# A change to a kernel

A Trainium2 kernel in Tile. Each change is traced through the code before it is run; then its result is given, and at the end why.

## The inputs

From the reference program:

~~~python
D_MODEL = 1024
BATCH = 1
SEQ = 256
DEPTH = 2
HEAD_DIM = 64
ROPE_THETA = 10000.0
NORM_EPS = 1e-6
NEG_INF = -1e30
D_FF = 4 * D_MODEL
Q_BLOCK = 128
MAX_POS_OFFSET = 4096
MLA_HEADS = 8
MLA_Q_RANK = 384
MLA_KV_RANK = 256
MLA_NOPE = 64
MLA_ROPE = 32
MLA_V = 64
DIL_CONFIGS = ((128, 1), (512, 4), (2048, 16))
DIL_GROUPS = len(DIL_CONFIGS)
DIL_HEADS = 4
DIFF_HEADS = 4
DIFF_DIM = 64
MOBA_HEADS = 8
MOBA_BLOCK = 256
MOBA_TOPK = 3
MOBA_Q_CHUNK = 32
N_EVEN = (DEPTH + 1) // 2
N_ODD = DEPTH // 2
EVEN_IN = MLA_Q_RANK + MLA_KV_RANK + MLA_ROPE + 3 * DIL_GROUPS * DIL_HEADS * HEAD_DIM
EVEN_OUT = MLA_HEADS * MLA_V + DIL_HEADS * HEAD_DIM
ODD_IN = 3 * DIFF_HEADS * 2 * DIFF_DIM + 3 * MOBA_HEADS * HEAD_DIM
ODD_OUT = DIFF_HEADS * 2 * DIFF_DIM + MOBA_HEADS * HEAD_DIM
GRID_W = 64
CTX_LEN = 256
N_EVEN_2 = (DEPTH + 1) // 2
N_ODD_2 = DEPTH // 2
C_HYENA = D_MODEL // 2
C_NA = D_MODEL - C_HYENA
NA_HEAD_DIM = 32
NA_HEADS = C_NA // NA_HEAD_DIM
NA_WIN_R = 8
def setup_inputs(seed=0):
    out = dict(first_inputs(seed))
    for name, value in second_inputs(seed + 1).items():
        if name != "x":
            out[name + "_2"] = value
    return out
def setup_inputs(seed=0):
    import zlib
    import numpy as np
    out = dict(_drawn_inputs(seed))
    spreads = {}
    factors = {'mla_q_lat_norm': 3.303,
     'mla_q_norm': 2.969,
     'mla_k_norm': 2.714,
     'dil_q_norm': 4.504,
     'dil_k_norm': 3.349,
     'diff_k_norm': 4.126,
     'moba_q_norm': 3.867,
     'moba_k_norm': 4.651,
     'hy_short_b_2': 2.991,
     'hy_f_freq_2': 4.273,
     'na_rpb_2': 8.479,
     'final_g_2': 8.3,
     'b_router_2': 2.951}
    for name, (base, spread) in spreads.items():
        noise = np.random.default_rng([zlib.crc32(name.encode()), seed]).standard_normal(out[name].shape)
        drawn = base * np.exp(spread * noise) if base else spread * noise
        out[name] = __import__('jax').numpy.asarray(drawn.astype(out[name].dtype))
    for name, factor in factors.items():
        out[name] = (out[name] * factor).astype(out[name].dtype)
    return out
~~~

## The kernel

This version passes the check below. Parts that the changes do not touch are left out, as marked.

~~~python
import math
from contextlib import ExitStack, closing
from functools import partial
from itertools import chain
import numpy as np
import concourse.bass as bass
import concourse.tile as tile
from concourse import mybir
F32 = mybir.dt.float32
F32R = mybir.dt.float32r
BF = mybir.dt.bfloat16
I32 = mybir.dt.int32
# ... lines 13 to 16 left out
D = 1024
# ... lines 18 to 21 left out
SUB = 1024
NE = 8
# ... lines 24 to 34 left out
def packed(w, width, mode):
    out = []
    for m in w:
        K, N = m.shape
        m = m.reshape(K // 128, 128, N)
        for c0 in range(0, N, width):
            c = m[:, :, c0:c0 + width]
            if mode == "k":
                per = 2 * max(1, SUB // c.shape[2])
# ... lines 44 to 47 left out
def packed_ada(w):
    out = []
    for m in w:
        for p in range(6):
            b = m[:, p * D:(p + 1) * D]
            out.append((b if p in (2, 5) else b.T).reshape(4, 2, 128, D).transpose(0, 2, 1, 3).ravel())
# ... lines 54 to 72 left out
    ph = 2 * np.pi * ((n[:, None] * n[None, :]) % 256) / 256
# ... lines 74 to 84 left out
def brow(ap, off, n, parts=128):
    return bass.AP(tensor=ap.tensor, offset=ap.offset + off, ap=[[0, parts], [1, n]])
def dram(ap, off, dims):
    return bass.AP(tensor=ap.tensor, offset=ap.offset + off, ap=dims)
# ... lines 89 to 91 left out
def lagged(*lists):
    out = []
    n = len(lists[0])
    for i in range(n + len(lists) - 1):
        for s, l in enumerate(lists):
# ... lines 97 to 108 left out
class Chunk:
    def __init__(self, key, src, nk, cols, mode):
        self.key, self.src, self.nk, self.cols, self.mode = key, src, nk, cols, mode
        self.raw, self.parts = {}, {}
        if mode == "k":
            self.per = max(1, SUB // cols)
# ... lines 115 to 123 left out
        self.held = False
        self.raw = {}
class Net:
    def __init__(self, ctx, tc, I, C, out, probe=None, stop=None):
        self.ctx, self.tc, self.nc = ctx, tc, tc.nc
        self.I, self.C, self.out = I, C, out
# ... lines 130 to 133 left out
        self.room, self.pools = [], 0
# ... lines 135 to 141 left out
    def order(self, i, name="w"):
        self.tc.stamp_issue_order_token(i.ins, name)
# ... lines 144 to 146 left out
    def setup_stream(self, groups):
        self.seq, self.keys, self.held = [], {}, set()
        for main, side, *late in groups:
# ... lines 150 to 152 left out
            if late:
                late[1] = [it.key for it, _ in m].index(late[1])
                h = len(self.seq) + late[1] + len(s) - late[0]
                self.held |= set(range(h, h + late[0]))
            self.seq += spread(m, s, *late)
        self.pos = 0
# ... lines 159 to 162 left out
    def fetch(self, it, j):
        self.room.append(self.room.pop(0))
        raw = self.room[-1]()
        j0, j1 = j, min(j + 2, it.n)
        if isinstance(it, Ada):
            v = raw.rearrange("p (k c) -> p k c", k=2)
            self.order(self.nc.sync.dma_start(raw, dram(it.src[0], it.src[1] + j * 128 * D, [[2 * SUB, 128], [1, 2 * SUB]])))
# ... lines 170 to 176 left out
            k0, k1, c0, c1 = 0, it.nk, j0 * 128, j1 * 128
            o = 128 * it.nk * c0
        m = (k1 - k0) * (c1 - c0)
        self.order(self.nc.sync.dma_start(raw[:, :m], dram(it.src[0], it.src[1] + o, [[m, 128], [1, m]])))
        v = raw[:, :m].rearrange("p (k c) -> p k c", k=k1 - k0)
        for i in range(j0, j1):
            if it.mode == "k":
                it.raw[i] = v[:, i * it.per - k0:min(k1, (i + 1) * it.per) - k0, :]
            else:
                it.raw[i] = v[:, :, i * 128 - c0:(i + 1) * 128 - c0]
    def widen(self, n, at=0, side="left"):
        pool = self.ctx.enter_context(self.tc.tile_pool(name="raw%d" % self.pools, bufs=n, side=side, reuse_waits="tile"))
        self.pools += 1
        self.room[at:at] = n * [lambda: pool.tile([128, 2 * SUB], F32, name="rawm")]
    def pump(self, upto):
        while self.done < min(upto, len(self.seq)):
            it, j = self.seq[self.done]
            self.done += 1
            if j % 2 == 0:
                self.fetch(it, j)
            src = it.raw.pop(j)
            if isinstance(it, Ada):
                self.ada_part(it, j, src)
                continue
            self.flush(AGE)
            _, nk, nc_ = src.shape
            hi = self.ws.tile([128, SUB], F32R, name="whi", tag="whi")
            lo = self.ws.tile([128, SUB], F32R, name="wlo", tag="wlo")
# ... lines 205 to 214 left out
    def w(self, key, kb, c0, n, ahead=None):
# ... lines 216 to 219 left out
        while not (self.seq[self.pos][0] is it and self.seq[self.pos][1] == j):
            self.pos += 1
            assert self.pos < len(self.seq), key
        p = self.pos + 1
# ... lines 224 to 233 left out
    def ada_part(self, it, j, src):
        nc = self.nc
        if not it.row:
            if j == 0:
                it.acc = [self.sm.tile([128, 8], F32, name="msum", tag="msum") for _ in it.runs]
            for r, (vec, (dst, bias, plus)) in enumerate(it.runs):
                acc = it.acc[r]
                out = src if r == len(it.runs) - 1 else self.new_acc()
                self.order(nc.vector.scalar_tensor_tensor(out, src, 1.0, self.crow[vec], op0=ALU.mult, op1=ALU.mult,
                                                          accum_out=acc[:, j:j + 1]))
# ... lines 244 to 254 left out
        if j == 0:
            self.order(nc.scalar.activation(it.acc, src, AF.Copy, scale=c))
# ... lines 257 to 260 left out
        def finish(tiles=None):
            ends = []
            for h in range(2):
                s = slice(h * 512, (h + 1) * 512)
                ps = tiles[h] if tiles else self.ps.tile([128, 512], F32, name="pt", tag="t")
                nc.tensor.matmul(ps, self.ones, it.acc[:, s], start=True, stop=True)
                end = partial(nc.vector.tensor_tensor, out.t[:, s], ps, out.t[:, s], ALU.add)
                if tiles:
                    ends.append(end)
                else:
                    self.order(end())
            return ends
        self.pend.append((self.done, finish, it))
# ... lines 274 to 289 left out
    def scale(self, P, s):
# ... lines 291 to 294 left out
    def rstd(self, dst, ss, n, eps=EPS):
# ... lines 296 to 304 left out
        o(v.tensor_scalar(dst.bitcast(I32), a.bitcast(I32), -0.5, 1597463007.0, op0=ALU.mult, op1=ALU.add))
# ... lines 306 to 326 left out
    def rms(self, x, sq, use, also=None):
        v, o = self.nc.vector, self.order
        ops = []
        for t in range(2):
            ss = self.sm.tile([128, 2], F32, name="ss", tag="ss")
            for hf in range(2):
                o(self.nc.scalar.activation(sq[:, t], x[:, t, hf * 512:(hf + 1) * 512], AF.Square, scale=D ** -0.5,
                                            accum_out=ss[:, hf:hf + 1]))
# ... lines 335 to 337 left out
            ops.append((ss, [w[:, i:i + 1] for i in range(6)]))
        for ss, (a, y, u, b, c, z) in ops:
            o(v.tensor_scalar(a, ss[:, 0:1], ss[:, 1:2], EPS, op0=ALU.add, op1=ALU.add))
            o(v.tensor_scalar(y.bitcast(I32), a.bitcast(I32), -0.5, 1597463007.0, op0=ALU.mult, op1=ALU.add))
# ... lines 342 to 352 left out
    def diag(self, x, tag="xn", bufs=1, keep=None):
        w = self.big.tile([128, D], F32, name="dg", tag=tag, bufs=bufs)
        dg = w[:, 0:256].rearrange("p (a b) -> p a b", a=2)
        sq = w[:, None, 512:].to_broadcast([128, 2, 512])
# ... lines 357 to 360 left out
        self.rms(x, sq, use)
        return dg
    def raw_start(self):
        self.cps = []
        self.raw = (self.big.tile([128, KB, T], F32, name="raw", tag="xn"), self.sm.tile([128, 2, 2], F32, name="ssq", tag="ss"))
    def raw_part(self, x, t, hf):
        nc, (f, ss) = self.nc, self.raw
# ... lines 368 to 372 left out
        self.order(nc.scalar.activation(f, x[:, t, hf * 512:(hf + 1) * 512].rearrange("p (a b) -> p a b", a=4), AF.Square,
                                        scale=D ** -0.5, accum_out=ss[:, t, hf:hf + 1]))
        self.cps.append((f, p))
        for n in {1: 0, 2: 1, 3: 3}.get(2 * t + hf, 0) * [0]:
            self.order(nc.scalar.copy(*self.cps.pop(0)))
    def rstd2(self, ss):
        v, o = self.nc.vector, self.order
        ops = []
        for t in range(2):
            w = self.sm.tile([128, 6], F32, name="rms", tag="rms")
            ops.append([w[:, i:i + 1] for i in range(6)])
        for t, (a, y, u, b, c, z) in enumerate(ops):
            o(v.tensor_scalar(a, ss[:, t, 0:1], ss[:, t, 1:2], EPS, op0=ALU.add, op1=ALU.add))
        for a, y, u, b, c, z in ops:
            o(v.tensor_scalar(y.bitcast(I32), a.bitcast(I32), -0.5, 1597463007.0, op0=ALU.mult, op1=ALU.add))
        for i in range(3):
            for a, y, u, b, c, z in ops:
                m, off, src, dst = ((a, -3.0, y, z), (b, -3.0, z, y), (c, 0.375, y, z))[i]
                o(v.scalar_tensor_tensor(u, m, src, src, op0=ALU.mult, op1=ALU.mult))
            for a, y, u, b, c, z in ops:
                m, off, src, dst = ((a, -3.0, y, z), (b, -3.0, z, y), (c, 0.375, y, z))[i]
                o(v.scalar_tensor_tensor(dst, u, off, src, op0=ALU.add, op1=ALU.mult))
            if i < 2:
                for a, y, u, b, c, z in ops:
                    o(v.tensor_scalar((b, c)[i], a, (0.25, -1.0 / 128)[i], None, op0=ALU.mult))
        return [w[5] for w in ops]
# ... lines 399 to 403 left out
    def normT(self, x, mod, into=None, dg=None, R=None, row=None):
        nc = self.nc
        if into is None:
            raw, ss = self.raw
            f = [raw[:, k] for k in range(KB)]
            hi = self.big.tile([128, KB, T], F32R, name="th", tag="th")
            lo = self.big.tile([128, KB, T], F32R, name="tl", tag="tl")
            with self.tc.high_priority(300):
                ends = []
                if row:
                    p = self.pa.tile([128, 2, 512], F32, name="sc", tag="acc")
                    ends = self.late(row[0], row[1:], "c" if row[0] < 2 else "c2", [p[:, 0], p[:, 1]])
                if R is None:
                    R = self.spread_rows(self.rstd2(ss))
                A, B = mod()
# ... lines 419 to 421 left out
                for k in range(KB):
                    self.order(nc.vector.scalar_tensor_tensor(f[k], f[k], A[:, k:k + 1], R, op0=ALU.mult, op1=ALU.mult))
# ... lines 424 to 431 left out
        with self.tc.high_priority(300):
            dg = dg or self.diag(x)
            A, B = mod()
            for k2 in range(KB // 2):
# ... lines 436 to 440 left out
                f = self.big.tile([128, 2, T], F32, name="hf", tag="hf", bufs=2)
                for k in range(2 * k2, 2 * k2 + 2):
                    self.colsplit(hi[:, k], lo[:, k], p[:, k % 2], A[:, k:k + 1],
                                  B[:, k:k + 1] if B is not None else None, k, f[:, k % 2])
        return hi, lo
    def colsplit(self, hi, lo, p, a, b, i, f=None):
        nc = self.nc
        if f is None:
            f = self.big.tile([128, T], F32, name="hf", tag="hf", bufs=2)
        if b is None:
            self.order(nc.scalar.activation(f, p, AF.Copy, scale=a))
        else:
            self.order(nc.scalar.activation(f, p, AF.Identity, scale=a, bias=b))
# ... lines 454 to 468 left out
    def projT2(self, keys, hT, outs):
        ws = [[self.w(key, k, fb * 128, 128, ahead=0 if i < len(keys) - 1 else 3) for k in range(KB)]
              for i, (key, fb) in enumerate(keys)]
# ... lines 472 to 482 left out
    def out_mm(self, acc, key, hT, kbs, k0, first, last, gate=None):
        kbs = list(kbs)
        if last:
            self.ready(gate[0], (gate[1],), "c" if gate[0] < 2 else "c2")
        def one(t, hf, i, w):
            k = kbs[i]
            j = self.mm3(acc[t][hf],
                         (hT[0][:, k, t * 128:(t + 1) * 128], hT[1][:, k, t * 128:(t + 1) * 128]),
                         w, first and i == 0, last and i == len(kbs) - 1)
            if last and i == len(kbs) - 1:
                self.order(j, "p")
        n = len(kbs)
        m = n - 2 if last else n
# ... lines 496 to 501 left out
        for t in range(2 if last else 0):
# ... lines 503 to 505 left out
    def residual(self, x, acc, key, raw=True):
        gate = self.gate[key]
        if raw:
            self.raw_start()
        with self.tc.high_priority(300):
            for t in range(2):
                for hf in range(2):
                    s = slice(hf * 512, (hf + 1) * 512)
                    m = self.big.tile([128, 512], F32, name="rt", tag="hf", bufs=2)
                    self.order(self.nc.vector.tensor_tensor(m, acc[t][hf], gate[:, s], ALU.mult))
# ... lines 516 to 520 left out
    def headnorm(self, src, nh, d, tmp):
        nc = self.nc
        nc.scalar.activation(tmp, src, AF.Square)
        ss = self.sm.tile([128, 2, nh], F32, name="hss", tag="hss", bufs=2)
        nc.vector.reduce_sum(ss, tmp, axis=AX.X)
        self.rstd(ss, ss, d)
        nc.vector.tensor_tensor(src, src, ss[:, :, :, None].to_broadcast([128, 2, nh, d]), ALU.mult)
    def rope_pool(self, d, rd, name, pool):
        return pool.tile([128, 2, d], F32, name=name + "A"), pool.tile([128, 2, rd], F32, name=name + "B")
    def rope_tables(self, g, d, rd, tabs):
        nc = self.nc
        n = rd // 2
        st = 32 // n
        o = d - rd
        A, Bt = tabs
        for t in range(2):
            cos, sin = self.cos[:, t, ::st], self.sin[:, t, ::st]
            if o:
                self.order(nc.gpsimd.tensor_copy(A[:, t, :o], g[:, :o]))
            for h in range(2):
                gs = g[:, o + h * n:o + (h + 1) * n]
                self.order(nc.gpsimd.tensor_tensor(A[:, t, o + h * n:o + (h + 1) * n], gs, cos, ALU.mult))
# ... lines 543 to 546 left out
        return A, Bt
# ... lines 548 to 553 left out
    def normrope(self, src, nh, d, rd, tabs, sq, rt):
        v = self.nc.vector
        A, Bt = tabs
        n = rd // 2
        o = d - rd
        self.nc.scalar.activation(sq, src, AF.Square)
        ss = self.sm.tile([128, 2, nh], F32, name="hss", tag="hss", bufs=2)
        v.reduce_sum(ss, sq, axis=AX.X)
# ... lines 562 to 566 left out
        v.tensor_tensor(src, src, A[:, :, None, :].to_broadcast([128, 2, nh, d]), ALU.mult)
# ... lines 568 to 571 left out
    def causal_scores(self, units, ph):
        ps = self.pa.tile([128, 2, 512], F32, name="sc", tag="acc")
        for c, a, b in ((0, 0, 0), (128, 1, 0), (256, 1, 1)):
# ... lines 575 to 577 left out
            for u, (q, k) in enumerate(units):
                self.mm(ps[:, u, c:c + 128], q[:, a * 128:a * 128 + 128], k[:, b * 128:b * 128 + 128], a != b, True)
        return ps
    def causal_exp(self, ps, scale, ph, normalise=True, factors=None):
        nc = self.nc
        mx = self.sm.tile([128, 4], F32, name="mx", tag="mx")
        self.order(nc.vector.reduce_max(mx[:, 0:2], ps[:, :, 0:128], axis=AX.X))
        nc.vector.reduce_max(mx[:, 2:4], ps[:, :, 128:384], axis=AX.X)
        if factors:
            m = mx.rearrange("p (a b) -> p a b", a=2)
            nc.vector.tensor_tensor(m, m, factors[1], ALU.mult)
            sc = [[factors[0][:, t, u:u + 1] for t in range(2)] for u in range(2)]
        else:
            nc.vector.tensor_scalar(mx, mx, -scale, None, op0=ALU.mult)
            sc = 2 * [2 * [scale]]
        P = ph.tile([128, 2, 384], F32, name="P", tag="P", bufs=2)
        sm = self.sm.tile([128, 4], F32, name="smx", tag="smx")
        for u in range(2):
            nc.scalar.activation(P[:, u, 0:128], ps[:, u, 0:128], AF.Exp, bias=mx[:, u:u + 1], scale=sc[u][0],
                                 accum_out=sm[:, u:u + 1])
            nc.scalar.activation(P[:, u, 128:384], ps[:, u, 128:384], AF.Exp, bias=mx[:, 2 + u:3 + u], scale=sc[u][1],
                                 accum_out=sm[:, 2 + u:3 + u])
        nc.vector.reciprocal(sm, sm)
        if normalise:
            for u in range(2):
                self.scale(P[:, u, 0:128], sm[:, u:u + 1])
                self.scale(P[:, u, 128:384], sm[:, 2 + u:3 + u])
# ... lines 605 to 612 left out
    def pipe(self, n, stages, order=None):
        st = [None] * n
# ... lines 615 to 620 left out
    def start(self):
        nc, I, C = self.nc, self.I, self.C
        e = self.ctx.enter_context
        self.cn = e(self.tc.tile_pool(name="cn", bufs=1, reuse_waits="tile"))
        self.ws = e(self.tc.tile_pool(name="ws", bufs=1, reuse_waits="tile"))
        self.sm = e(self.tc.tile_pool(name="sm", bufs=4, reuse_waits="tile"))
        self.sm.tile([128, 16], F32, name="even_out", bufs=1)
        self.big = e(self.tc.tile_pool(name="big", bufs=1, reuse_waits="tile"))
# ... lines 629 to 636 left out
        self.new_acc = lambda: ac.tile([128, D], F32, name="acc")
        bufs = {"raw": 5, "whi": 5, "wlo": 5}
        class WS:
            def tile(self, shape, dt, name, tag, bufs=None):
                return ws_tile(shape, dt, name=name, tag=tag, bufs=bufs or WS.b[tag])
            b = bufs
        self.ws = WS()
        self.room = 5 * [lambda: self.ws.tile([128, 2 * SUB], F32, name="raw", tag="raw")]
# ... lines 645 to 648 left out
        self.x = self.big.tile([128, 2, D], F32, name="x", tag="x")
        self.col = {}
        stage = self.big.tile([128, 512], F32, name="stage", tag="hf", bufs=2)
        stage = [stage[:, i * 128:(i + 1) * 128] for i in range(4)]
        def rows(srcs, q):
# ... lines 654 to 656 left out
            for _, ap, k in srcs:
                q.dma_start(t[r:r + k, :], dram(ap, 0, [[128, k], [1, 128]]))
# ... lines 659 to 673 left out
        self.R0 = self.big.tile([128, D], F32, name="R0", tag="gate", bufs=self.gate_bufs)[:, 0:T]
# ... lines 675 to 704 left out
        self.gate = {}
    def late_consts(self):
        nc, I, C = self.nc, self.I, self.C
        cn = self.b1
        g = nc.sync
        mf = self.big.tile([128, 2, D], F32, name="xn", tag="xn")
# ... lines 711 to 733 left out
    def ada_items(self, blk, layer, parts, vec, ctx=False):
        I = self.I
        W = I["ada_w"] if blk == 0 else I["w_ada_2"]
        Bd = I["ada_b"] if blk == 0 else I["b_ada_2"]
        L = blk * 2 + layer
        slot = {0: 0, 1: 1, 3: 2, 4: 3}
        its = []
# ... lines 741 to 752 left out
        its = [it for it in self.keys.values()
               if isinstance(it, Ada) and it.key[1] == L and it.key[2] in parts and it.key[3] == vec]
# ... lines 755 to 757 left out
        its = self.items(L, parts, vec)
# ... lines 759 to 761 left out
    def late(self, L, parts, vec, tiles):
        its = self.items(L, parts, vec)
# ... lines 764 to 767 left out
    def modA(self, L, half, norm):
        self.ready(L, (3 * half, 3 * half + 1), "c" if L < 2 else "c2")
        def get():
            A = self.sm.tile([128, 8], F32, name="mA", tag="mA")
# ... lines 772 to 774 left out
    def row_tile(self, key):
        if key not in self.gate:
            self.gate[key] = self.big.tile([128, D], F32, name="gate", tag="gate", bufs=self.gate_bufs)
# ... lines 778 to 784 left out
class Block1:
# ... lines 786 to 797 left out
    def even(self):
        n, nc = self.n, self.n.nc
        hT = n.normT(n.x, n.modA(0, 0, n.col["nmix"][:, 0:8]), R=n.R0)
        with ExitStack() as es:
# ... lines 802 to 866 left out
            qp = [n.pa.tile([128, 2, 512], F32, name="py", tag="acc") for _ in range(2)]
# ... lines 868 to 875 left out
            kp = [n.pa.tile([128, 2, 512], F32, name="py", tag="acc") for _ in range(2)]
# ... lines 877 to 890 left out
            sq = tmp[:, :, :768].rearrange("p t (h c) -> p t h c", c=96)
# ... lines 892 to 933 left out
            room, oM = {}, []
            def put(j):
                return room[j + 3][:, 3] if j + 3 in room else n.ps.tile([128, 512], F32, name="pg", tag="g")[:, :T]
            def m_o(j, st):
# ... lines 938 to 941 left out
                if not oM:
                    oM.append(n.big.tile([128, 2, 4, T], F32R, name="oM", tag="xn"))
# ... lines 944 to 973 left out
            def d_e(j, st):
                p0, p1 = st
                mx = n.sm.tile([128, 4], F32, name="mxd", tag="mx")[:, 0:2]
# ... lines 977 to 980 left out
                P = att.tile([128, 3, 384], F32, name="Pd", tag="P", bufs=2)
                nc.scalar.activation(P[:, :, 0:128], p0[:, :384].rearrange("p (g c) -> p g c", g=3), AF.Exp,
                                     bias=mx[:, 0:1], scale=0.125, accum_out=sm[:, 0:1])
                nc.scalar.activation(P[:, :, 128:384], p1[:, :3], AF.Exp, bias=mx[:, 1:2], scale=0.125,
                                     accum_out=sm[:, 1:2])
# ... lines 986 to 1025 left out
    def odd(self):
# ... lines 1027 to 1029 left out
        with ExitStack() as es:
# ... lines 1031 to 1042 left out
            for i in range(2):
                nc.vector.scalar_tensor_tensor(lj, lv[:, 2 * i], 1.0, lv[:, 2 * i + 1], op0=ALU.mult, op1=ALU.mult,
                                               accum_out=ls[:, i:i + 1])
# ... lines 1046 to 1131 left out
        acc = n.out_acc()
# ... lines 1133 to 1162 left out
class Block2:
# ... lines 1164 to 1173 left out
        n, nc, I, C = self.n, self.n.nc, self.n.I, self.n.C
# ... lines 1175 to 1203 left out
        n, nc, I, C = self.n, self.n.nc, self.n.I, self.n.C
# ... lines 1205 to 1272 left out
    def context(self):
        n, nc, I = self.n, self.n.nc, self.n.I
# ... lines 1275 to 1278 left out
        nc.gpsimd.dma_start(cx, dram(I["ctx_2"], 0, [[D, 128], [128 * D, 2], [1, D]]))
# ... lines 1280 to 1285 left out
    def even(self):
        n, nc, I, C = self.n, self.n.nc, self.n.I, self.n.C
        g = nc.gpsimd
        mod = n.modA(2, 0, n.col["ng"][:, 0:8])
        with ExitStack() as es:
# ... lines 1291 to 1299 left out
            ks.append(n.big.tile([128, 4, 2 * T], F32R, name="nk1", tag="xn"))
            with n.tc.tile_pool(name="nev", bufs=3, reuse_waits="tile") as ev:
                flat = [[n.dr.tile([512, w], F32R, name="n%s%d" % (nm, i)) for i in range(2)]
                        for nm, w in (("qd", T), ("kd", 2 * T))]
                def put(i, b2, c, p):
# ... lines 1305 to 1309 left out
                    else:
                        nc.scalar.activation(hi, p, AF.Copy, scale=32 ** -0.5)
                        nc.vector.scalar_tensor_tensor(lo, p, 32 ** -0.5, hi.bitcast(F32), op0=ALU.mult, op1=ALU.subtract)
                    for j, a in enumerate((hi, lo)):
                        g.dma_start(dram(d, j * 256 * w + c, [[w, 128], [128 * w, 2], [1, T]]), a)
                ws = []
                for src, c in ((hc, T), (hT, 0)):
                    for j2 in range(0, 4, 2):
                        p = n.ps.tile([128, 2, T], F32, name="pg", tag="g")
                        for f in range(2):
                            if src is hc:
                                ws.append([n.w(("win", 4), k, (j2 + f) * 128, 128, ahead=0) for k in range(KB)])
# ... lines 1322 to 1329 left out
            def qk(b):
                if b == 2:
                    ks.append(n.big.tile([128, 4, 2 * T], F32R, name="nk2", tag="tl"))
                st = qs[b % 3], ks[b % 3]
                for i, parts in enumerate(((0, 0, 1, 1), (0, 1, 0, 1))):
                    d, w = flat[i][b // 2], flat[i][b // 2].shape[1]
                    for r, j in enumerate(parts):
                        g.dma_start(st[i][32 * r:32 * r + 32],
                                    dram(d, (j * 256 + b % 2 * 128) * w, [[w, 32], [32 * w, 4], [1, w]]))
                return st
            pv = [n.pa.tile([128, 2, 512], F32, name="py", tag="acc") for _ in range(2)]
            for k in range(KB):
                w = n.w(("win", 5), k, 0, 512)
                for s, src in enumerate((hT, hc)):
# ... lines 1344 to 1352 left out
            srow = n.big.tile([128, 512], F32, name="srow", tag="hf", bufs=2)[0:48, 0:128]
            g.dma_start(srow[0:36], dram(I["hy_short_w_2"], 0, [[128, 36], [1, 128]]))
            g.dma_start(srow[36:48], dram(I["hy_short_b_2"], 0, [[128, 12], [1, 128]]))
# ... lines 1356 to 1361 left out
            def conv(b, _):
# ... lines 1363 to 1366 left out
                nc.scalar.activation(o, p[:, :T], AF.Identity, scale=sw[:, 1, b:b + 1], bias=sw[:, 3, b:b + 1])
# ... lines 1368 to 1380 left out
            na = n.big.tile([128, 2, 4, T], F32R, name="na", tag="th")
# ... lines 1382 to 1387 left out
            g.dma_start(self.fwd, dram(C["hy_fwd"], 0, [[512, 128], [128 * 512, 2], [1, 512]]))
            g.dma_start(self.inv, dram(C["hy_inv"], 0, [[512, 128], [128 * 512, 2], [1, 512]]))
# ... lines 1390 to 1402 left out
            oa = n.big.tile([128, 2, 4, T], F32R, name="oa", tag="tl")
            oh, ol = oa[:, 0], oa[:, 1]
            for j in range(4):
# ... lines 1406 to 1409 left out
                f = n.big.tile([128, T], F32, name="hf", tag="hf", bufs=2)
# ... lines 1411 to 1422 left out
    def bias_rows(self):
        n, nc, I, C = self.n, self.n.nc, self.n.I, self.n.C
        self.biasd = n.dr.tile([128, NH * 219], F32, name="biasd")
        with ExitStack() as es:
# ... lines 1427 to 1429 left out
            for h in range(0, NH, 8):
                rev = rp.tile([128, 8, 219], F32, name="rev", bufs=1)
                raw = rp.tile([128, 8 * 219], F32, name="raw8", bufs=1)
                for r in range(2):
                    nc.sync.dma_start(rev[64 * r:64 * r + 64],
                                      dram(I["na_rpb_2"], (5 - r) * 31 + 15 - 63 + 465 * h, [[1, 64], [465, 8], [1, 219]]))
# ... lines 1436 to 1442 left out
    def neighborhood(self, qks, qk, v, nh, nl):
        n, nc, I, C = self.n, self.n.nc, self.n.I, self.n.C
        with ExitStack() as es:
            ph = es.enter_context(n.tc.tile_pool(name="nb", bufs=1, reuse_waits="tile"))
            mf = n.big.tile([128, T], F32, name="hf", tag="hf", bufs=2)
            nc.gpsimd.dma_start(mf, C["na_mask"])
            mask = ph.tile([128, T], BF, name="nmask")
            nc.vector.tensor_copy(mask, mf)
            raw = {}
            qks.append(qk(2))
            def scores(h, _):
                b = h // 4
                if h % 4 == 0:
                    if b == 1:
                        qks.append(qk(3))
# ... lines 1458 to 1460 left out
                for i, t in enumerate((1, 0)):
                    n.mm(s[:, i], qks[b][0][:, h % 4, t * 128:(t + 1) * 128], qks[b][1][:, h % 4], True, False)
                    n.mm(s[:, i, :T], n.eyeb, mask, False, True)
                return s
            sums = []
            def soft(h, s):
# ... lines 1467 to 1470 left out
                mx = n.sm.tile([128, 4], F32, name="mx2", tag="mx")[:, 0:2]
                sm = n.sm.tile([128, 4], F32, name="sm2", tag="smx")[:, 0:2]
                n.order(nc.vector.reduce_max(mx, s, axis=AX.X), "s")
# ... lines 1474 to 1476 left out
                n.order(nc.vector.tensor_scalar(mx, mx, -1.0, None, op0=ALU.mult), "s")
                P = ph.tile([128, 2, 512], F32, name="nP", bufs=2)
                for i in range(2):
                    nc.scalar.activation(P[:, i], s[:, i], AF.Exp, bias=mx[:, i:i + 1], accum_out=sm[:, i:i + 1])
                return P, sm
            def turn(h, st):
# ... lines 1483 to 1488 left out
                for k2 in range(2):
                    p = n.ps.tile([128, 2, T], F32, name="pt", tag="t")
                    for k in range(2):
                        for i, t in enumerate((1, 0)):
# ... lines 1493 to 1508 left out
    def ffn_items(self):
        n = self.n
        up = []
        for i in range(11):
            up.append([Chunk(("f%d" % k, i), (n.I["ffn_w%d_2" % k], i * 256 * D), KB, 256, "c") for k in (1, 3)])
        down = [Chunk(("f2", i), (n.I["ffn_w2_2"], i * 256 * D), 2, D, "k") for i in range(11)]
        return lagged(up, down)
    def ffn(self):
# ... lines 1517 to 1520 left out
        acc = n.out_acc()
        with ExitStack() as es:
            ph = es.enter_context(n.tc.tile_pool(name="ffn", bufs=2, reuse_waits="tile"))
            def up(i, _):
# ... lines 1525 to 1529 left out
                if i == 0:
                    n.projT2([(("f1", i), f) for f in range(2)], hT, [p[:, 0] for p in ps])
                    for f, p in enumerate(ps):
# ... lines 1533 to 1551 left out
    def fourier(self):
# ... lines 1553 to 1555 left out
        with ExitStack() as es:
            ph = es.enter_context(n.tc.tile_pool(name="four", bufs=1, reuse_waits="tile"))
            fd = ph.tile([128, 2, 512], F32, name="fd")
            g.dma_start(fd, dram(C["fft"], 0, [[512, 128], [128 * 512, 2], [1, 512]]))
# ... lines 1560 to 1573 left out
            oh = n.big.tile([128, KB, T], F32R, name="th", tag="th")
            ol = n.big.tile([128, KB, T], F32R, name="tl", tag="tl")
# ... lines 1576 to 1590 left out
    def moe_items(self):
        up, down = [], []
        for i in range(NE * 7):
            e, c = i // 7, i % 7
            up.append([Chunk(("e%d" % k, i), self.expert_src(k, e, c), KB, 512, "k") for k in (1, 3)])
            down.append(Chunk(("e2", i), self.expert_src(2, e, c), 4, D, "k"))
        return lagged(up, [[]] * len(up), down)
    def route_setup(self):
        n, nc, I, C = self.n, self.n.nc, self.n.I, self.n.C
# ... lines 1600 to 1603 left out
        g.dma_start(wr, dram(I["w_router_2"], 0, [[NE, 128], [128 * NE, KB], [1, NE]]))
        self.lbias = rp.tile([128, NE], F32, name="br")
        g.dma_start(self.lbias, brow(I["b_router_2"], 0, NE))
        self.low = rp.tile([128, NE, NE], F32, name="low")
        g.dma_start(self.low.rearrange("p a b -> p (a b)"), brow(C["lower8"], 0, 64))
        self.bef = rp.tile([128, 128], F32, name="bef")
        g.dma_start(self.bef, C["before"])
        A, Bs = self.moe_mod = n.modA(3, 1, n.col["ng"][:, 24:32])()
        self.wra = rp.tile([128, KB, NE], F32, name="wra")
        v.tensor_tensor(self.wra, wr, A[:, :, None].to_broadcast([128, KB, NE]), ALU.mult)
        v.tensor_tensor(wr, wr, Bs[:, :, None].to_broadcast([128, KB, NE]), ALU.mult)
# ... lines 1615 to 1618 left out
    def route(self, gate, mask, pos, over):
        n, nc, rp = self.n, self.n.nc, self.rp
        v = nc.vector
        xT = n.big.tile([128, KB, T], F32, name="tl", tag="tl")
# ... lines 1623 to 1626 left out
        def turn(t, hf):
# ... lines 1628 to 1632 left out
            turned.append((t, hf))
# ... lines 1634 to 1644 left out
        sq = n.big.tile([128, 2, 512], F32, name="rsq", tag="xn")
        n.rms(n.x, sq, use, turn)
        p = n.pa.tile([128, 2, 512], F32, name="sc", tag="acc")
        ends = n.late(3, (5,), "c2", [p[:, 0], p[:, 1]])
# ... lines 1649 to 1657 left out
        n.order(v.reduce_sum(rank, gt, axis=AX.X))
        n.order(v.tensor_scalar(mask, rank, 2.0, None, op0=ALU.is_lt))
        pp = n.ps.tile([128, 2, NE], F32, name="pt", tag="t")
        n.mm(pp[:, 0], self.bef, mask[:, 0], True, True)
        n.mm(pp[:, 1], n.ones, mask[:, 0], True, False)
        n.mm(pp[:, 1], self.bef, mask[:, 1], False, True)
        for t in range(2):
            v.tensor_scalar(self.scaled[:, t], mask[:, t], rs[:, t:t + 1], None, op0=ALU.mult)
        for e in ends:
            n.order(e())
        v.tensor_copy(pos, pp)
        def rest():
            mx = n.sm.tile([128, 4], F32, name="mx2", tag="mx")[:, 0:2]
            sm = n.sm.tile([128, 4], F32, name="sm2", tag="smx")[:, 0:2]
            v.reduce_max(mx, lg, axis=AX.X)
            v.tensor_scalar(mx, mx, -1.0, None, op0=ALU.mult)
            for t in range(2):
                nc.scalar.activation(gate[:, t], lg[:, t], AF.Exp, bias=mx[:, t:t + 1])
            v.tensor_tensor(gate, gate, mask, ALU.mult)
            v.reduce_sum(sm, gate, axis=AX.X)
            v.reciprocal(sm, sm)
            v.tensor_tensor(gate, gate, sm[:, :, None].to_broadcast([128, 2, NE]), ALU.mult)
            pp = n.ps.tile([128, NE], F32, name="pt", tag="t")
            n.mm(pp, n.ones, mask[:, 0], True, False)
            n.mm(pp, n.ones, mask[:, 1], False, True)
# ... lines 1683 to 1685 left out
            v.tensor_copy(over, most)
        return rest
    def slot_maps(self, e, base, pos, mask, slots, ph, name="mPT"):
        n, v = self.n, self.n.nc.vector
        P = ph.tile([128, 2, 128], F32, name="mP")
        Q = ph.tile([128, 2, 128], F32, name="mQ")
        for t in range(2):
            m = n.sm.tile([128, 1], F32, name="ps1")
            v.tensor_scalar(m, pos[:, t, e:e + 1], -float(base), None, op0=ALU.add)
            v.tensor_scalar(Q[:, t], slots, m, self.scaled[:, t, e:e + 1], op0=ALU.is_equal, op1=ALU.mult)
            v.tensor_scalar(P[:, t], slots, m, mask[:, t, e:e + 1], op0=ALU.is_equal, op1=ALU.mult)
# ... lines 1697 to 1703 left out
    def moe(self):
        n, nc, I, C = self.n, self.n.nc, self.n.I, self.n.C
        n.widen(1, AT1)
        with ExitStack() as es:
            ph = es.enter_context(n.tc.tile_pool(name="moe", bufs=1, reuse_waits="tile"))
            gate = ph.tile([128, 2, NE], F32, name="mgate")
            mask = ph.tile([128, 2, NE], F32, name="mmask")
            pos = ph.tile([128, 2, NE], F32, name="mpos")
            self.scaled = ph.tile([128, 2, NE], F32, name="mscaled")
            over = ph.tile([128, 1], I32, name="mover")
            slots = ph.tile([128, 128], F32, name="mslots")
            ph.tile([128, 56], F32, name="even_out")
            nc.gpsimd.iota(slots, pattern=[[1, 128]], base=0, channel_multiplier=0, allow_small_or_imprecise_dtypes=True)
            rest = self.route(gate, mask, pos, over)
            A, Bs = self.moe_mod
            wk = es.enter_context(n.tc.tile_pool(name="mwk", bufs=2, reuse_waits="tile"))
            acc = n.big.tile([128, 2, D], F32, name="macc", tag="xn")
            nc.gpsimd.memset(acc, 0.0)
            xe, ye, PT = {}, {}, {}
            def gather(e):
                if e % 2:
                    xs = wk.tile([128, 2, KB, 128], F32R, name="xo", bufs=1)
                else:
                    xs = n.big.tile([128, 2, KB, 128], F32R, name="th", tag="th")
                Q, PT[e], turn = self.slot_maps(e, 0, pos, mask, slots, ph)
                for k4 in range(2):
                    p = n.ps.tile([128, 4, 128], F32, name="pt", tag="t")
                    f = n.big.tile([128, 4, 128], F32, name="hf", tag="hf", bufs=2)
# ... lines 1732 to 1734 left out
                    for k in range(4):
                        j = 4 * k4 + k
                        nc.scalar.activation(f[:, k], p[:, k], AF.Identity, scale=A[:, j:j + 1], bias=Bs[:, j:j + 1])
# ... lines 1738 to 1742 left out
            def up(i, _):
# ... lines 1744 to 1747 left out
                for j, nm in enumerate(("e1", "e3")):
                    for k in range(KB):
                        n.mm3(p[:, j], (xe[e][0][:, k], xe[e][1][:, k]), n.w((nm, i), k, 0, 512), k == 0, k == KB - 1)
                s = wk.tile([128, 512], F32, name="ms", bufs=1)
                g = wk.tile([128, 512], F32, name="mg")
# ... lines 1753 to 1755 left out
            def turn(i, g):
                p = n.ps.tile([128, 4, 128], F32, name="pt", tag="t")
                for f in range(4):
                    n.tp(p[:, f], g[:, f * 128:(f + 1) * 128])
                gg = n.big.tile([128, 2, 4, 128], F32R, name="gg", tag="gate", bufs=n.gate_bufs)
                gh, gl = gg[:, 0], gg[:, 1]
                n.split(gh, gl, p)
                return gh, gl
            def down(i, st):
                e, c = i // 7, i % 7
                if c == 0:
                    ye[e] = [n.ps.tile([128, 512], F32, name="pg", tag="g") for _ in range(2)]
# ... lines 1768 to 1785 stand in the diff
                        y = ye[e][hf]
                        if e == NE - 1:
                            y = n.big.tile([128, 512], F32, name="hf", tag="hf", bufs=2)
                            nc.vector.tensor_tensor(y, ye[e][hf], gt[:, hf * 512:(hf + 1) * 512], ALU.mult)
                        n.split(yh[:, hf], yl[:, hf], y)
                    ye[e] = yh, yl
                return None
            gt = n.gate[3, 5]
            def add(e, t, hf, p):
                a = acc[:, t, hf * 512:(hf + 1) * 512]
                nc.vector.scalar_tensor_tensor(a, p, gate[:, t, e:e + 1], a, op0=ALU.mult, op1=ALU.add)
            def late(e, t, hf, p):
                a = acc[:, t, hf * 512:(hf + 1) * 512]
                m = wk.tile([128, 512], F32, name="ms", bufs=1)
                nc.vector.scalar_tensor_tensor(m, p, gate[:, t, e:e + 1], gt[:, hf * 512:(hf + 1) * 512],
                                               op0=ALU.mult, op1=ALU.mult)
                nc.vector.tensor_tensor(a, a, m, ALU.add)
            def back(i, _):
                e, c = i // 7, i % 7
                if c < 6:
                    return
                for hf in range(2):
                    for t in range(2):
                        p = n.ps.tile([128, 512], F32, name="pt", tag="t")
                        q = PT[e][:, t]
                        n.mm(p, q, ye[e][0][:, hf], True, False)
                        n.mm(p, q, ye[e][1][:, hf], False, True)
                        add(e, t, hf, p)
                if e == NE - 2:
# ... lines 1815 to 1820 stand in the diff
            n.acs.close()
# ... lines 1822 to 1831 stand in the diff
        rv = nc.values_load(over[0:1, 0:1], min_val=0, max_val=1)
        with n.tc.If(rv > 0):
            for e in range(NE):
                Q, Pt, turn = self.slot_maps(e, 128, pos, mask, slots, ph, "oPT")
                turn()
                x = wk.tile([128, KB, 128], F32, name="xo", bufs=1)
                for k4 in range(2):
                    p = n.ps.tile([128, 4, 128], F32, name="pt", tag="t")
                    for k in range(4):
                        j = 4 * k4 + k
                        for t in range(2):
                            n.mm(p[:, k], n.x[:, t, j * 128:(j + 1) * 128], Q[:, t], t == 0, t == 1)
                    for k in range(4):
                        j = 4 * k4 + k
                        nc.scalar.activation(x[:, j], p[:, k], AF.Identity, scale=A[:, j:j + 1], bias=Bs[:, j:j + 1])
                y = n.pa.tile([128, 2, 512], F32, name="sc", tag="acc")
                y = [y[:, hf] for hf in range(2)]
                for c in range(7):
                    p = n.pa.tile([128, 2, 512], F32, name="sc", tag="acc")
                    for j, nm in enumerate((1, 3)):
                        for k4 in range(2):
                            w = n.ws.tile([128, 2 * SUB], F32, name="raw", tag="raw")
                            ap, o = self.expert_src(nm, e, c)
                            nc.sync.dma_start(w, dram(ap, o + k4 * 256 * D, [[2048, 128], [1, 2048]]))
# ... lines 1856 to 1858 left out
                    s = wk.tile([128, 512], F32, name="ms", bufs=1)
                    g = wk.tile([128, 512], F32, name="mg")
# ... lines 1861 to 1865 left out
                    gT = wk.tile([128, 4, 128], F32, name="ms", bufs=1)
                    n.cp(gT, p)
                    for f2 in range(2):
                        w = n.ws.tile([128, 2 * SUB], F32, name="raw", tag="raw")
                        ap, o = self.expert_src(2, e, c)
                        nc.sync.dma_start(w, dram(ap, o + f2 * 256 * D, [[2048, 128], [1, 2048]]))
# ... lines 1872 to 1876 left out
                ys = [n.big.tile([128, 512], F32, name="hf", tag="hf", bufs=2) for _ in range(2)]
                for hf in range(2):
                    n.cp(ys[hf], y[hf])
                for t in range(2):
                    for hf in range(2):
                        p = n.ps.tile([128, 512], F32, name="pt", tag="t")
                        n.mm(p, Pt[:, t].bitcast(F32), ys[hf])
                        add(e, t, hf, p)
    def finish(self, x, fg):
        n, nc = self.n, self.n.nc
        n.probe("x8", x)
        xn = n.big.tile([128, 2, D], F32, name="xn", tag="th")
# ... lines 1889 to 1902 stand in the diff
    net.start()
    b1, b2 = Block1(net), Block2(net)
    def side(k):
        return [it for b, l, ps in SIDE[k] for it in net.ada_items(b, l, ps, "c2" if b else "c", (b, l) == (1, 0) and 0 in ps)]
    steps = [
        (b1.even, lambda: b1.even_items(), side(0), 24, ("eout", 0)),
        (lambda: b1.mlp(0), lambda: b1.mlp_items(0), side(1)),
        (b1.odd, b1.odd_items, side(2)),
        (lambda: b1.mlp(1), lambda: b1.mlp_items(1), side(3)),
        (b2.even, b2.even_items, side(4)),
# ... lines 1913 to 1924 left out
        for hf in range(2):
            net.raw_part(net.x, t, hf)
    R = net.spread_rows(net.rstd2(net.raw[1]))
# ... lines 1928 to 1935 left out
    for i, (run, *_) in enumerate(steps):
# ... lines 1937 to 1952 left out
def spread(main, side, late=0, at=0):
    out, k = [], 0
    early = len(side) - late
    n = at if late else int(len(main) * .75)
    for i, m in enumerate(main):
        if late and i == at:
            out += side[k:]
            k = len(side)
        out.append(m)
        while k < early and k * n <= (i - 3) * early:
            out.append(side[k])
            k += 1
    return out + side[k:]
def _kernel_names():
    return ["x", "c", "positions", "ada_w", "ada_b", "norm_mix", "norm_mlp", "mlp_w1", "mlp_w2", "even_w_in",
# ... lines 1968 to 1972 left out
            "w_fourier_2", "w_router_2", "b_router_2", "moe_w1_2", "moe_w3_2", "moe_w2_2", "final_g_2"]
def kernel(**inputs):
# ... lines 1975 to 1978 left out
    arrays, I, C = {}, {}, {}
    for group, given in ((I, {k: inputs[k] for k in _kernel_names()}), (C, constants())):
        pre = "in_" if group is I else "const_"
        for k, a in given.items():
# ... lines 1983 to 1985 left out
            elif k == "w_in_2":
                a = np.concatenate([packed(a[:, :, i * 512:(i + 1) * 512], 512, "k" if i == 5 else "c") for i in range(6)])
            elif k in PACK:
# ... lines 1989 to 1997 left out
~~~

## The check

Each version is built for the chip and then run in the instruction-level simulator with its race detector on. The run must end, and the outputs must be finite and agree with the reference within bounds. A version can fail by a data race, a semaphore race, a deadlock, NaN or inf, wrong values, a read of memory that it has not written, or a refusal by the build. The simulator fills memory that was never written with NaN and refuses most reads of bytes that still belong to an earlier tile. Tile gives a tile its slot at its first write; tiles of one tag take their slots in the order in which the code first writes them, while other ready work may be reordered; a deadlock over slots is found when the kernel is built. The race detector takes semaphore waits and drains, with what follows from them, as order. Queue order serves between TensorE's matmuls and transposes, except in the row-tile case below; on another engine it does not order a compute instruction's write after an earlier compute instruction's read, whatever the distance. It also counts as data races, when nothing orders them, two engines on one PSUM bank and 32-partition quadrant, reads included; two matmuls from different row tiles of one tiling mode into one bank and quadrant; and two Pool instructions in which different Q7 cores both read or both write the same 16 partitions, the cores being counted from each operand's start partition. A wait on an engine's compute instruction covers its earlier compute instructions. Most reads of SBUF or PSUM bytes last written under another tensor's name are refused, padding included.

## Change 1, to the kernel above

~~~diff
--- before.py
+++ after.py
@@ -1768,18 +1768,25 @@
                 def part(f, hf, w):
                     n.mm3(ye[e][hf], (st[0][:, f], st[1][:, f]), w, c == 0 and f == 0, c == 6 and f == 3)
                 last = i == 7 * NE - 1
+                if last:
+                    for hf in range(2):
+                        fg.append(wk.tile([128, 512], F32, name="mg"))
+                        nc.gpsimd.dma_start(fg[hf], brow(I["final_g_2"], hf * 512, 512))
                 m = 2 if last else 4
                 with n.tc.high_priority(3000) if last else ExitStack():
                     for f in range(m):
                         for hf in range(2):
                             part(f, hf, n.w(("e2", i), f, hf * 512, 512))
+                        if last and f == 0:
+                            flag = st[0].bitcast(I32)[0:1, 0, 0:1]
+                            nc.gpsimd.tensor_copy(flag, over[0:1, 0:1])
                     ws = [[n.w(("e2", i), f, hf * 512, 512) for hf in range(2)] for f in range(m, 4)]
                     for hf in range(2):
                         for f in range(m, 4):
                             part(f, hf, ws[f - m][hf])
                 if c == 6:
                     if e == NE - 1:
-                        self.overflow(A, Bs, pos, mask, gate, slots, over, acc, wk, ph, late)
+                        self.overflow(A, Bs, pos, mask, gate, slots, flag, acc, wk, ph, late)
                     yy = n.big.tile([128, 2, 2, 512], F32R, name="tl", tag="tl")
                     yh, yl = yy[:, 0], yy[:, 1]
                     for hf in range(2):
@@ -1815,6 +1822,7 @@
                     for t in range(2):
                         nc.vector.tensor_tensor(acc[:, t], acc[:, t], gt, ALU.mult)
                         nc.gpsimd.tensor_tensor(acc[:, t], acc[:, t], n.x[:, t], ALU.add)
+            fg = []
             gather(0)
             rest()
             self.rxs.close()
@@ -1822,10 +1830,6 @@
             n.widen(NR, AT2, "right")
             n.probe("gate", gate)
             drain(n.pipe(NE * 7, [up, turn, down, back], (0, 2, 1, 3)))
-            fg = []
-            for hf in range(2):
-                fg.append(wk.tile([128, 512], F32, name="mg"))
-                nc.gpsimd.dma_start(fg[hf], brow(I["final_g_2"], hf * 512, 512))
             self.finish(acc, fg)
     def overflow(self, A, Bs, pos, mask, gate, slots, over, acc, wk, ph, add):
         n, nc = self.n, self.n.nc
@@ -1889,14 +1893,23 @@
         ss = n.sm.tile([128, 2, 2], F32, name="ssq", tag="ss")
         for hf in range(2):
             for t in range(2):
-                n.order(nc.scalar.activation(xn[:, t, 0:512], x[:, t, hf * 512:(hf + 1) * 512], AF.Square, scale=D ** -0.5,
-                                             accum_out=ss[:, t, hf:hf + 1]))
-        for t, r in enumerate(n.rstd2(ss)):
-            for hf in range(2):
+                v = x[:, t, hf * 512:(hf + 1) * 512]
+                sq = n.big.tile([128, 512], F32, name="hf", tag="hf", bufs=2)
+                n.order(nc.scalar.activation(sq, v, AF.Square, scale=D ** -0.5, accum_out=ss[:, t, hf:hf + 1]))
+                if (t, hf) != (1, 1):
+                    n.order(nc.gpsimd.tensor_tensor(xn[:, t, hf * 512:(hf + 1) * 512], v, fg[hf], ALU.mult))
+        r = n.rstd2(ss)
+        for hf in range(2):
+            for t in range(2):
                 s = slice(hf * 512, (hf + 1) * 512)
-                nc.vector.scalar_tensor_tensor(xn[:, t, s], x[:, t, s], r, fg[hf], op0=ALU.mult, op1=ALU.mult)
-                (nc.scalar if hf else nc.sync).dma_start(
-                    dram(n.out, t * 128 * D + hf * 512, [[D, 128], [1, 512]]), xn[:, t, s])
+                o = xn[:, t, s]
+                if (t, hf) == (1, 1):
+                    n.order(nc.vector.scalar_tensor_tensor(o, x[:, t, s], r[t], fg[hf], op0=ALU.mult, op1=ALU.mult))
+                elif hf:
+                    n.order(nc.vector.tensor_scalar(o, o, r[t], None, op0=ALU.mult))
+                else:
+                    n.order(nc.scalar.activation(o, o, AF.Copy, scale=r[t]))
+                (nc.scalar if hf else nc.sync).dma_start(dram(n.out, t * 128 * D + hf * 512, [[D, 128], [1, 512]]), o)
 def build(ctx, tc, I, C, out, probe=None, upto=99):
     net = Net(ctx, tc, I, C, out, probe)
     net.gate_bufs = 2
~~~

### Trace

1. Diff, in order.
 - `down`: on the last trip it takes two `wk` tiles named `mg` ([128,512] F32) and fills them by GpSimd DMA from `final_g_2`. After the f=0 matmuls it copies `over[0:1,0:1]` into one word of `st[0]`, seen as I32. `overflow` receives `flag` in place of `over`.
 - Closure: `fg = []` moves ahead of `gather(0)`. The old allocation and loads after the pipe are gone.
 - `finish`: the squares go to tiles of tag `hf`. Three quarters are premultiplied by `fg` on GpSimd into `xn`, then scaled on VectorE or ScalarE. The (1,1) quarter keeps the fused form. The loop becomes hf outer, t inner.

2. Names and closures. `fg` is a local of `moe` bound before the pipe runs, so `down` sees it. `flag` is set only when `last and f == 0`. With i=55, m=2 and f in (0,1), it is set at f=0. The use sits under `c == 6` and `e == NE - 1`, which is e=7, i=55, the same trip. It is bound before use.

3. Is the flag address legal, and does it destroy live data? `gh = gg[:, 0]` has shape [128,4,128], so `[0:1, 0, 0:1]` gives [1,1], partition 0, f-index 0, column 0. The f=0 matmuls read `st[0][:, 0]` for hf=0 and hf=1, and both are written in the code before the copy. The later parts use f=1, 2 and 3, which are other columns. The copy must follow the f=0 matmul reads, and Tile tracks that write-after-read with a semaphore. Both operands are in SBUF, so GpSimd may touch them. The copied value is 0 or 1 in I32, exact even through an fp32 datapath. `values_load(over[0:1, 0:1], ...)` takes [0:1,0:1] of a [1,1] access pattern, which stays inside it. The bytes keep the name of tile `gg`, and the copy writes them before the load. Nothing wrong there.

4. Is `over` written before the copy? `rest()` runs after `gather(0)` and before the pipe, and ends in `v.tensor_copy(over, most)`. The copy at i=55 depends on that write through the tile. Settled.

5. Slots of `mg`. The pool is `wk = ... tile_pool(name="mwk", bufs=2, ...)`, and the request `wk.tile([128, 512], F32, name="mg")` gives no `bufs`, so the tag has two slots. The new tiles carry no variable of their own and are named `mg`, so they share the tag of `g` in `up`.
 - First trips: g(0) takes slot 0, g(1) takes slot 1, and g(2) waits for turn(0), the last reader of g(0).
 - Middle trip, i=30: g(30) takes slot 0 once turn(28) has read g(28).
 - Last trips: g(54) takes slot 0 and g(55) takes slot 1. `down(55, st)` receives turn(55)'s result, so turn(54) and turn(55) are already in the code. fg[0] takes slot 0 after turn(54), and fg[1] takes slot 1 after turn(55).
 No cycle arises up to this point.

6. Who takes `mg` next? Still in `down(55)`, the code calls `self.overflow(A, Bs, pos, mask, gate, slots, flag, acc, wk, ph, late)` with the same `wk`. Inside its `tc.If`, for each e and c, stands `g = wk.tile([128, 512], F32, name="mg")`. This is the third `mg` request after g(55), with fg[0] and fg[1] holding both slots. The lines that write it (1861 to 1865) are left out, but the tile is the only printed home of the gated product, which is then transposed into `gT`.

7. When are fg[0] and fg[1] released? Their readers are all in `finish`: the GpSimd `tensor_tensor(xn..., v, fg[hf], ALU.mult)` for three quarters, and the `scalar_tensor_tensor(... fg[hf] ...)` for (1,1). `finish` is called only after `drain(n.pipe(...))`, so after `overflow`. A release depends on all accessors of the tile.

8. Can reordering break this? The `finish` reads have input `x=acc`. `acc` is written inside the If block by `late`, passed as `add`, and again by `back(55)`, so each quarter's read depends on the block. The block is scheduled as one discrete unit, and its instructions do not mix with outside ones. Could the fg DMAs be put off until after the If? Tiles of one tag are first written in code order, and the fg loads come before overflow's `g`. So the wait is: overflow `g` → release of fg[0] → reads in `finish` → `acc` complete → overflow finished → overflow `g`. This is a cycle, and it does not depend on whether the branch is taken at run time, since slots are given at build. The removed block shows the contrast: there fg was requested after the pipe, so overflow's `g` tiles had already come and gone.

9. Remaining places: `finish`.
 - `hf` has two slots. The four `sq` tiles have no reader after their own activation, so they rotate freely.
 - `xn` is written on GpSimd, then rewritten in place on ScalarE or VectorE; these are tile dependencies with semaphores.
 - The (1,1) quarter has no earlier write and is written fully by the fused instruction.
 - `r[t]` is `w[5]`, a [128,1] column from `rstd2`. `AF.Copy` with an AP scale also appears in `colsplit`.
 - Numerically, (x·g)·r against (x·r)·g differs only by rounding.
 - All DMA destinations cover the four distinct quarters once.

10. Does the DMA of fg race anything? `brow` reads DRAM input with step 0 over 128 partitions, and a source may repeat. The destination slot was last read by the transposes of turn(54) or turn(55), and the slot wait covers them.

11. Weighing. The flag, the closure and `finish` hold. The tag `mg` needs three live tiles from two slots on every schedule, and the third's release lies behind its own completion. The forecast is that the build finds this slot cycle and reports a deadlock before any simulation. The remaining doubt is the unseen write of overflow's `g`.

Verdict before the run: it deadlocks (chance of passing: 4 in 100).

### Result

The version deadlocked.

~~~text
DeadlockException: Deadlock detected!
Tile mg_20306 (needed by I-20236, BassTileConditionalBlock from kernel.py::1837) is waiting for a slot of tag 'mg' (without tag= or offset=, a tile's tag is its name) of pool 'mwk' (bufs=2); all of that tag's slots are held by mg_20193, mg_20195.
If the tiles on a line above must be live at the same time, raise bufs= for their tag or give some of them another tag.
  line 2006, in kernel: with _tile.TileContext(nc) as tc:
~~~

## Trying a fix

Steps 6 to 8 found this fault: `mg_20193` and `mg_20195` are the two `fg` tiles, and the conditional block `I-20236` needs a third `mg` for its `g`. The repair must take that `g` from slots free before `finish`; the two `hf` slots of `n.big` have the same size.

~~~diff
--- before.py
+++ after.py
@@ -1862,5 +1862,5 @@
                                 n.mm(p[:, j], x[:, 4 * k4 + k], w[:, k], k4 == 0 and k == 0, k4 == 1 and k == 3)
                     s = wk.tile([128, 512], F32, name="ms", bufs=1)
-                    g = wk.tile([128, 512], F32, name="mg")
+                    g = n.big.tile([128, 512], F32, name="hf", tag="hf", bufs=2)
                     nc.scalar.activation(s, p[:, 0], AF.Silu)
                     nc.vector.tensor_tensor(g, s, p[:, 1], ALU.mult)
~~~

`fg` can keep both `mg` slots until `finish`, since the block no longer asks for one. The block already takes `ys` from `hf`; each `g` should end with its transposes, before `ys`, and the tiles `y` and `sq` come after it. An `hf` slot holds 2 KiB per partition already, so no space is added. The left-out users of `g`, and a fault in `flag` or `finish` that the deadlock hid, are the remaining risk. Chance of passing: 85 in 100.

The patched version was refused by the build.

~~~text
DOES NOT COMPILE: [INTERNAL_ERROR] [NCC_INLA001] Unhandled exception with message: === BIR verification failed ===
Reason: Instruction output is consumed by FP32r matmult I-20197 but is not rounded to FP32r
Instruction: I-20203
Opcode: TensorCopy
Instruction Source: (TensorCopy: I-20203)Source Kernel "kernel:"File "kernel.py",line 1782
Output index: 0
Argument AP:
Access Pattern: [[1024,1],[1,1]]
Offset: 0
Memory Location: {gg_20190}@SB<0,120320>(128x4096)#Internal DebugInfo: <gg_20190||[128, 2, 4, 128]>
[cut]
~~~

### A second try, on top of the first

The run shows that the slot deadlock is gone; the build now refuses a second fault, which the deadlock had hidden. Instruction `I-20203` is a `TensorCopy` with a one-element output at offset 0 of `gg_20190`, a tile of shape [128, 2, 4, 128]. That is `nc.gpsimd.tensor_copy(flag, over[0:1, 0:1])`, whose `flag` is `st[0].bitcast(I32)[0:1, 0, 0:1]`. `gg` is an F32R tile that the matmuls of `down` read, and the verifier asks that what fills such memory be rounded to FP32r. An I32 copy is not, although the consumer `I-20197` has a lower number than the copy. Step 3 weighed overlap and value, not this rule. The message is cut after its first frames. The flag must lie in memory that no FP32r matmul reads and stay an integer. Tag `mx` of `n.sm` offers a slot of four words, and no printed line of `overflow` or `finish` requests it.

~~~diff
--- before.py
+++ after.py
@@ -1779,5 +1779,5 @@
                             part(f, hf, n.w(("e2", i), f, hf * 512, 512))
                         if last and f == 0:
-                            flag = st[0].bitcast(I32)[0:1, 0, 0:1]
+                            flag = n.sm.tile([128, 4], I32, name="flag", tag="mx")[0:1, 0:1]
                             nc.gpsimd.tensor_copy(flag, over[0:1, 0:1])
                     ws = [[n.w(("e2", i), f, hf * 512, 512) for hf in range(2)] for f in range(m, 4)]
~~~

The copy becomes I32 to I32 in a tile of its own, so the FP32r rule no longer touches it. The four `mx` slots exist already and hold 16 bytes per partition, so no space is added, and their printed users end before the last trip. The copy no longer waits for the f=0 matmul reads; only its dependence on `over` is needed for the value. A further fault in `finish`, never simulated so far, is the main doubt. Chance of passing: 85 in 100.

The patched version passed the check.

The run confirms that both faults are gone, on the simulator and not on a chip. The patch cures them: the block's `g` needs no `mg` slot, and `flag` lies outside FP32r memory. It gives up the wait of the copy for the f=0 matmul reads, so nothing printed holds `flag` back to that point. That `g` fits `hf` rested partly on left-out lines, as the first forecast said.

## Why change 1 failed

Tiles of one tag share its `bufs` slots, the name being the tag where none is given, and a slot is freed only after all accessors of its tile. The rule comes from the message and from Tile's description. Before change 1 the `fg` tiles were requested after the pipe, when the block's `g` tiles had been used.

The second rule comes from the build: as its message puts it for this `TensorCopy`, an instruction output that an FP32r matmult consumes must be rounded to FP32r. It was applied here although the matmul that the message names, `I-20197`, has a lower number than the copy. The f=0 matmuls, which come before the copy in the code, read the very word that it writes, so the message does not show whether the build judges by the bytes or by the whole tile. Before the change `over` was passed to `overflow` directly, and no integer was written into `gg`.

On a chip. The build stops while the instructions are being ordered, so no program exists and nothing reaches a chip.

The trace in hindsight. The forecast was right. Step 5 found the shared tag and its two slots, and steps 6 to 8 decided the case. Step 6 rested in part on left-out lines for the write of `g`; the message settles that doubt. Step 3's "Nothing wrong there" did not hold: its reasoning on overlap and value left out the rounding rule, and the build refused the I32 copy into `st[0]` once the deadlock was gone. Step 11 repeats the error where it says that the flag holds. The deadlock stopped the build before steps 9 and 10 were tested; the lines of `finish` and the loads of `fg` that they treat passed in the patched version.

To carry over. When a change moves a tile request ahead of a conditional block, count all tiles of that tag, by name where no `tag` is given, including requests inside the block. Then check whether the moved tile's last reader depends on the block. When a change writes a new value into a borrowed tile, check also whether matmuls that read the borrowed tile, earlier ones included, demand a rounding that the new write does not give.
